# Final RMS norm reworked: squares and weight scaling moved into the last MLP stage, output transposes split by halves between two engines

A Trainium2 kernel in raw Bass, reviewed for correctness before it was run.

## The reference

~~~python
import jax, jax.numpy as jnp
from jax import lax
import numpy as np
D_MODEL = 1024
BATCH = 1
SEQ = 1024
DEPTH = 2
DEC_BATCH = 8
DEC_SEQ = 8
PAST_LEN = 8192
PAGE_SIZE = 128
N_EVEN = (DEPTH + 1) // 2
N_ODD = DEPTH // 2
HG_HEADS = 4
HG_KDIM = 128
HG_VDIM = D_MODEL // 2 // HG_HEADS
HG_QDIM = HG_HEADS * HG_KDIM
HG_WIDTH = HG_HEADS * HG_VDIM
MLA_HEADS = 4
QK_NOPE = 128
QK_ROPE = 64
V_HEAD = 128
Q_LORA = 384
KV_LORA = 256
LAT_DIM = KV_LORA + QK_ROPE
MLA_WIDTH = MLA_HEADS * V_HEAD
MLA_SCALE = (QK_NOPE + QK_ROPE) ** -0.5
ROPE_THETA = 10000.0
Q_BLOCK = 128
NEG_BIG = -1e30
TINY = 1e-30
GLA_HEADS = 4
GLA_KEY = D_MODEL // 2
GLA_VAL = D_MODEL
GLA_HK = GLA_KEY // GLA_HEADS
GLA_HV = GLA_VAL // GLA_HEADS
GATE_RANK = 16
GATE_TAU = 16.0
D_FF = 4 * D_MODEL
CHUNK = 64
EPS = 1e-6
EVEN_SPLIT = [HG_QDIM, HG_QDIM, HG_WIDTH, HG_WIDTH, Q_LORA, KV_LORA, QK_ROPE]
EVEN_COLS = sum(EVEN_SPLIT)
ODD_SPLIT = [GLA_KEY, GLA_KEY, GLA_VAL, GLA_VAL, GATE_RANK]
ODD_COLS = sum(ODD_SPLIT)
kernel_name = 'hybrid_hgrn2_mla_gla_decode_step'
def _split(x, sizes):
    idx = np.cumsum(sizes)[:-1].tolist()
    return jnp.split(x, idx, axis=-1)
def rmsnorm(x, w):
    xf = x.astype(jnp.float32)
    y = xf * lax.rsqrt(jnp.mean(xf * xf, axis=-1, keepdims=True) + EPS)
    return (y * w.astype(jnp.float32)).astype(x.dtype)
def rope(x, pos):
    half = x.shape[-1] // 2
    inv = ROPE_THETA ** (-jnp.arange(half, dtype=jnp.float32) / half)
    ang = pos.astype(jnp.float32)[:, None] * inv[None, :]
    cos = jnp.cos(ang)[:, None, :]
    sin = jnp.sin(ang)[:, None, :]
    x1 = x[..., :half].astype(jnp.float32)
    x2 = x[..., half:].astype(jnp.float32)
    return jnp.concatenate([x1 * cos - x2 * sin, x1 * sin + x2 * cos], axis=-1).astype(x.dtype)
def gated_linear_scan(q, k, v, log_f, s0):
    B, T, H, K = q.shape
    V = v.shape[-1]
    L = min(CHUNK, T)
    n = -(-T // L)
    pad = n * L - T
    def blocks(a):
        a = jnp.pad(a.astype(jnp.float32), ((0, 0), (0, pad), (0, 0), (0, 0)))
        return a.reshape(B, n, L, H, a.shape[-1]).transpose(1, 0, 3, 2, 4)
    qc, kc, vc, gc = blocks(q), blocks(k), blocks(v), blocks(log_f)
    causal = jnp.tril(jnp.ones((L, L), dtype=bool))[:, :, None]
    def step(S, inp):
        qb, kb, vb, gb = inp
        b = jnp.cumsum(gb, axis=2)
        o_inter = jnp.einsum('bhtk,bhkv->bhtv', qb * jnp.exp(b), S)
        diff = b[:, :, :, None, :] - b[:, :, None, :, :]
        decay = jnp.where(causal, jnp.exp(jnp.minimum(diff, 0.0)), 0.0)
        scores = jnp.sum(qb[:, :, :, None, :] * decay * kb[:, :, None, :, :], axis=-1)
        o = o_inter + jnp.einsum('bhts,bhsv->bhtv', scores, vb)
        b_last = b[:, :, -1, :]
        k_dec = kb * jnp.exp(b_last[:, :, None, :] - b)
        S_new = jnp.exp(b_last)[..., None] * S + jnp.einsum('bhsk,bhsv->bhkv', k_dec, vb)
        return S_new, o
    S, o = lax.scan(step, s0.astype(jnp.float32), (qc, kc, vc, gc))
    o = o.transpose(1, 0, 3, 2, 4).reshape(B, n * L, H, V)[:, :T]
    return o.astype(v.dtype), S.astype(s0.dtype)
def hgrn2_mixer(q_raw, f_raw, i_raw, g_raw, lb, norm_w, s0):
    B, T, _ = q_raw.shape
    shp_k = (B, T, HG_HEADS, HG_KDIM)
    z = f_raw.reshape(shp_k).astype(jnp.float32)
    lbh = lb.reshape(HG_HEADS, HG_KDIM).astype(jnp.float32)
    f = lbh + (1.0 - lbh) * jax.nn.sigmoid(z)
    log_f = jnp.log(jnp.maximum(f, TINY))
    k = (1.0 - lbh) * jax.nn.sigmoid(-z)
    q = jax.nn.silu(q_raw.reshape(shp_k)) * (HG_KDIM ** -0.5)
    v = i_raw.reshape(B, T, HG_HEADS, HG_VDIM)
    o, s_new = gated_linear_scan(q, k, v, log_f, s0)
    o = rmsnorm(o, norm_w) * jax.nn.silu(g_raw.reshape(B, T, HG_HEADS, HG_VDIM))
    return o.reshape(B, T, HG_WIDTH), s_new
def mla_attend(q_lat, q_pe, lat, q_pos, k_pos):
    c_kv = lat[..., :KV_LORA]
    k_pe = lat[..., KV_LORA:]
    s = (jnp.einsum('bqhc,bkc->bhqk', q_lat, c_kv, preferred_element_type=jnp.float32)
         + jnp.einsum('bqhr,bkr->bhqk', q_pe, k_pe, preferred_element_type=jnp.float32)) * MLA_SCALE
    s = jnp.where(k_pos[None, :] <= q_pos[:, None], s, NEG_BIG)
    p = jax.nn.softmax(s, axis=-1)
    return jnp.einsum('bhqk,bkc->bqhc', p.astype(lat.dtype), c_kv)
def mla_mixer(c_q, c_kv_raw, k_r, pos, past_lat, q_norm_w, w_uq, kv_norm_w, w_uk, w_uv):
    B, T, _ = c_q.shape
    q = (rmsnorm(c_q, q_norm_w) @ w_uq).reshape(B, T, MLA_HEADS, QK_NOPE + QK_ROPE)
    q_nope = q[..., :QK_NOPE]
    q_pe = rope(q[..., QK_NOPE:], pos)
    c_kv = rmsnorm(c_kv_raw, kv_norm_w)
    k_pe = rope(k_r[:, :, None, :], pos)[:, :, 0, :]
    rows = jnp.concatenate([c_kv, k_pe], axis=-1)
    q_lat = jnp.einsum('bthn,hcn->bthc', q_nope, w_uk)
    if past_lat is None:
        blk = min(Q_BLOCK, T)
        nb = T // blk
        def blockwise(a):
            return a.reshape(B, nb, blk, *a.shape[2:]).swapaxes(0, 1)
        out = lax.map(lambda qs: mla_attend(qs[0], qs[1], rows, qs[2], pos),
                      (blockwise(q_lat), blockwise(q_pe), pos.reshape(nb, blk)))
        out = out.swapaxes(0, 1).reshape(B, T, MLA_HEADS, KV_LORA)
    else:
        lat = jnp.concatenate([past_lat, rows], axis=1)
        k_pos = jnp.arange(lat.shape[1])
        out = mla_attend(q_lat, q_pe, lat, pos, k_pos)
    o = jnp.einsum('bthc,hcv->bthv', out, w_uv)
    return o.reshape(B, T, MLA_WIDTH), rows
def even_mixer(h, pos, past_lat, s0, lb, w_in, hg_norm_w, q_norm_w, w_uq, kv_norm_w, w_uk, w_uv, w_out):
    hq, hf, hi, hg, cq, ckv, kr = _split(h @ w_in, EVEN_SPLIT)
    o_a, s_new = hgrn2_mixer(hq, hf, hi, hg, lb, hg_norm_w, s0)
    o_b, rows = mla_mixer(cq, ckv, kr, pos, past_lat, q_norm_w, w_uq, kv_norm_w, w_uk, w_uv)
    return jnp.concatenate([o_a, o_b], axis=-1) @ w_out, rows, s_new
def gla_mixer(h, s0, w_in, w_a2, b_a, norm_w, w_out):
    B, T, _ = h.shape
    q, k, v, r, a1 = _split(h @ w_in, ODD_SPLIT)
    log_a = jax.nn.log_sigmoid((a1 @ w_a2 + b_a).astype(jnp.float32)) / GATE_TAU
    shp_k = (B, T, GLA_HEADS, GLA_HK)
    o, s_new = gated_linear_scan(q.reshape(shp_k) * (GLA_HK ** -0.5), k.reshape(shp_k),
                                 v.reshape(B, T, GLA_HEADS, GLA_HV), log_a.reshape(shp_k), s0)
    o = rmsnorm(o, norm_w) * jax.nn.silu(r.reshape(B, T, GLA_HEADS, GLA_HV))
    return o.reshape(B, T, GLA_VAL) @ w_out, s_new
def sq_relu_mlp(h, w_up, w_down):
    a = jax.nn.relu(h @ w_up)
    return (a * a) @ w_down
def setup_inputs(seed: int = 0) -> dict:
    key = jax.random.key(seed)
    ks = jax.random.split(key, 25)
    f32 = jnp.float32
    def nrm(k, shape, scale):
        return jax.random.normal(k, shape, f32) * scale
    def gain(k, shape):
        return 1.0 + 0.02 * jax.random.normal(k, shape, f32)
    n_pages = PAST_LEN // PAGE_SIZE
    n_used = DEC_BATCH * n_pages
    n_phys = -(-n_used * 5 // 4)
    page_table = jax.random.permutation(ks[5], n_phys)[:n_used].reshape(DEC_BATCH, n_pages).astype(jnp.int32)
    return {
        'x_prompt': nrm(ks[0], (BATCH, SEQ, D_MODEL), 1.0),
        'x_sample': nrm(ks[1], (DEC_BATCH, DEC_SEQ, D_MODEL), 1.0),
        'cache_mla': nrm(ks[2], (N_EVEN, n_phys, PAGE_SIZE, LAT_DIM), 1.0),
        'state_hgrn': nrm(ks[3], (N_EVEN, DEC_BATCH, HG_HEADS, HG_KDIM, HG_VDIM), 0.5),
        'state_gla': nrm(ks[4], (N_ODD, DEC_BATCH, GLA_HEADS, GLA_HK, GLA_HV), 0.5),
        'page_table': page_table,
        'norm_mix': gain(ks[6], (DEPTH, D_MODEL)),
        'norm_mlp': gain(ks[7], (DEPTH, D_MODEL)),
        'norm_final': gain(ks[8], (D_MODEL,)),
        'w_in_even': nrm(ks[9], (N_EVEN, D_MODEL, EVEN_COLS), D_MODEL ** -0.5),
        'lower_bounds': nrm(ks[10], (N_EVEN, HG_QDIM), 0.5),
        'hgrn_norm': gain(ks[11], (N_EVEN, HG_VDIM)),
        'q_norm': gain(ks[12], (N_EVEN, Q_LORA)),
        'w_uq': nrm(ks[13], (N_EVEN, Q_LORA, MLA_HEADS * (QK_NOPE + QK_ROPE)), Q_LORA ** -0.5),
        'kv_norm': gain(ks[14], (N_EVEN, KV_LORA)),
        'w_uk': nrm(ks[15], (N_EVEN, MLA_HEADS, KV_LORA, QK_NOPE), QK_NOPE ** -0.5),
        'w_uv': nrm(ks[16], (N_EVEN, MLA_HEADS, KV_LORA, V_HEAD), KV_LORA ** -0.5),
        'w_out_even': nrm(ks[17], (N_EVEN, HG_WIDTH + MLA_WIDTH, D_MODEL), (HG_WIDTH + MLA_WIDTH) ** -0.5),
        'w_in_odd': nrm(ks[18], (N_ODD, D_MODEL, ODD_COLS), D_MODEL ** -0.5),
        'w_alpha2': nrm(ks[19], (N_ODD, GATE_RANK, GLA_KEY), GATE_RANK ** -0.5),
        'b_alpha': nrm(ks[20], (N_ODD, GLA_KEY), 0.01),
        'gla_norm': gain(ks[21], (N_ODD, GLA_HV)),
        'w_out_odd': nrm(ks[22], (N_ODD, GLA_VAL, D_MODEL), GLA_VAL ** -0.5),
        'w_up': nrm(ks[23], (DEPTH, D_MODEL, D_FF), D_MODEL ** -0.5),
        'w_down': nrm(ks[24], (DEPTH, D_FF, D_MODEL), D_FF ** -0.5),
    }
def reference(x_prompt, x_sample, cache_mla, state_hgrn, state_gla, page_table, norm_mix, norm_mlp,
              norm_final, w_in_even, lower_bounds, hgrn_norm, q_norm, w_uq, kv_norm, w_uk, w_uv,
              w_out_even, w_in_odd, w_alpha2, b_alpha, gla_norm, w_out_odd, w_up, w_down):
    B, T, _ = x_prompt.shape
    Bd, Td, _ = x_sample.shape
    n_pages = page_table.shape[1]
    past_len = n_pages * PAGE_SIZE
    pos_p = jnp.arange(T)
    pos_s = past_len + jnp.arange(Td)
    p_lb = jax.nn.softmax(lower_bounds.astype(jnp.float32), axis=0)
    lbs = jnp.cumsum(p_lb, axis=0) - p_lb[0]
    zero_hg = jnp.zeros((B, HG_HEADS, HG_KDIM, HG_VDIM), x_prompt.dtype)
    zero_gla = jnp.zeros((B, GLA_HEADS, GLA_HK, GLA_HV), x_prompt.dtype)
    xp, xs = x_prompt, x_sample
    mla_p, mla_s, hg_p, hg_s, gla_p, gla_s = [], [], [], [], [], []
    for layer in range(DEPTH):
        hp = rmsnorm(xp, norm_mix[layer])
        hs = rmsnorm(xs, norm_mix[layer])
        if layer % 2 == 0:
            e = layer // 2
            past = cache_mla[e][page_table].reshape(Bd, past_len, LAT_DIM)
            wts = (lbs[e], w_in_even[e], hgrn_norm[e], q_norm[e], w_uq[e], kv_norm[e],
                   w_uk[e], w_uv[e], w_out_even[e])
            dp, rows_p, sp = even_mixer(hp, pos_p, None, zero_hg, *wts)
            ds, rows_s, ss = even_mixer(hs, pos_s, past, state_hgrn[e], *wts)
            mla_p.append(rows_p)
            mla_s.append(rows_s)
            hg_p.append(sp)
            hg_s.append(ss)
        else:
            o = layer // 2
            wts = (w_in_odd[o], w_alpha2[o], b_alpha[o], gla_norm[o], w_out_odd[o])
            dp, sp = gla_mixer(hp, zero_gla, *wts)
            ds, ss = gla_mixer(hs, state_gla[o], *wts)
            gla_p.append(sp)
            gla_s.append(ss)
        xp = xp + dp
        xs = xs + ds
        xp = xp + sq_relu_mlp(rmsnorm(xp, norm_mlp[layer]), w_up[layer], w_down[layer])
        xs = xs + sq_relu_mlp(rmsnorm(xs, norm_mlp[layer]), w_up[layer], w_down[layer])
    y_prompt = rmsnorm(xp, norm_final)
    y_sample = rmsnorm(xs, norm_final)
    return (y_prompt, y_sample, jnp.stack(mla_p), jnp.stack(mla_s), jnp.stack(hg_p),
            jnp.stack(hg_s), jnp.stack(gla_p), jnp.stack(gla_s))
_drawn_inputs = setup_inputs
def setup_inputs(seed=0):
    import zlib
    import numpy as np
    out = dict(_drawn_inputs(seed))
    spreads = {}
    factors = {'norm_final': 8.93,
     'hgrn_norm': 4.408,
     'q_norm': 8.0,
     'kv_norm': 3.267,
     'b_alpha': 8.0,
     'gla_norm': 27.215,
     'norm_mlp': 2.668}
    for name, (base, spread) in spreads.items():
        noise = np.random.default_rng([zlib.crc32(name.encode()), seed]).standard_normal(out[name].shape)
        drawn = base * np.exp(spread * noise) if base else spread * noise
        out[name] = __import__('jax').numpy.asarray(drawn.astype(out[name].dtype))
    for name, factor in factors.items():
        out[name] = (out[name] * factor).astype(out[name].dtype)
    return out
~~~

## The kernel before

This version passed the check below.

Parts that the change does not touch are left out, as marked.

~~~python
from contextlib import ExitStack
import numpy as np
import concourse.bass as bass
from concourse import mybir
F32 = mybir.dt.float32
F32R = mybir.dt.float32r
I32 = mybir.dt.int32
ACT = mybir.ActivationFunctionType
ALU = mybir.AluOpType
AX = mybir.AxisListType
P = 128
D = 1024
KD = D // P
SEQ = 1024
NB, TS = 8, 8
NS = NB * TS
T = SEQ + NS
HEADS = 4
CHUNKS = [(0, 384), (384, 352), (736, 352)]
NC = len(CHUNKS)
FF = 4096
EVEN_COLS = 2752
ODD_COLS = 3088
Q_LORA, KV_LORA, ROPE = 384, 256, 64
LAT = KV_LORA + ROPE
PAGES = 64
SCALE = (128 + ROPE) ** -0.5
ROPE_THETA = 10000.0
NEG = -1e30
EPS = 1e-6
TINY = 1e-30
GATE_RANK, GATE_TAU = 16, 16.0
LEVELS = [1, 2, 4, 8, 16, 32, 64]
Z_Q, Z_F, Z_I, Z_G, Z_CQ, Z_CKV, Z_KR = 0, 512, 1024, 1536, 2048, 2432, 2688
G_Q, G_K, G_V, G_R, G_A = 0, 512, 1024, 2048, 3072
Z_ROWS = 3072
class Kit:
    pass
class Stage:
# ... lines 40 to 47 left out
    def sb(self, name, shape, dt=F32):
        return self.stack.enter_context(self.nc.sbuf_tensor(f"{self.name}_{name}", shape, dt))
    def ps(self, name, shape, dt=F32):
        return self.stack.enter_context(self.nc.psum_tensor(f"{self.name}_{name}", shape, dt))
    def sem(self, name):
        self.sems.append(self.nc.alloc_semaphore(f"{self.name}_{name}"))
        return self.sems[-1]
    def carried(self, name):
        return self.nc.alloc_semaphore(f"{self.name}_{name}")
# ... lines 57 to 72 left out
def load_stage(nc, K, following):
    TILES = 9
    def rows(tile):
        return P if tile < 8 else NS
    with Stage(nc, "load") as s:
# ... lines 78 to 84 left out
        def fetch(eng, tile):
            src = xp[tile * P:(tile + 1) * P, :] if tile < 8 else xs
            eng.dma_start(xin[0:rows(tile), tile, :], src).then_inc(xin_in[tile], 16)
        @block.sync
        def _(sp):
            fetch(sp, 0)
            for tile in range(2, TILES, 2):
                fetch(sp, tile)
            load_following(sp, K, following, following_in)
            sp.wait_ge(following_in, 16)
        @block.gpsimd
        def _(pool):
            pool.memset(K.ones[:], 1.0)
            pool.memset(K.eps[:], EPS)
            with nc.allow_non_contiguous_dma(reason="a column of each norm weight, once"):
                for n, w in enumerate([K.norm_mix[0], K.norm_mlp[0], K.norm_mix[1], K.norm_mlp[1]]):
                    pool.dma_start(K.norms[:, n, :], w.rearrange("(k p) -> p k", p=P)).then_inc(const_in, 16)
            pool.wait_ge(const_in, 4 * 16)
        @block.tensor
        def _(pe):
            pe.wait_ge(ident_in, 16)
            for tile in range(TILES):
                n, i = rows(tile), tile % 2
                pe.wait_ge(xin_in[tile], 16)
                for half in range(2):
                    if tile >= 2:
                        pe.wait_ge(copied_lo if half == 0 else copied_hi, tile - 1)
                    for k in range(4):
                        c = (4 * half + k) * P
                        last = pe.transpose(tp[2 * i + half][:, k, 0:n], xin[0:n, tile, c:c + P], K.ident[0:n, 0:n])
                    last.then_inc(turned, 1)
            pe.wait_ge(copied_hi, 8)
            keep_running(pe, K, tp[3][:, 0, :], 4)
        def copy_out(eng, copy, half, copied):
            for tile in range(TILES):
                n = rows(tile)
                eng.wait_ge(turned, 2 * tile + half + 1)
                copy(K.xT[:, 4 * half:4 * half + 4, tile * P:tile * P + n], tp[2 * (tile % 2) + half][:, :, 0:n]
                     ).then_inc(copied, 1)
        @block.scalar
        def _(act):
            act.dma_start(K.ident[:], K.c_ident).then_inc(ident_in, 16)
            for tile in range(1, TILES, 2):
                fetch(act, tile)
            copy_out(act, lambda o, x: act.activation(o, x, ACT.Copy), 0, copied_lo)
        @block.vector
        def _(dve):
            copy_out(dve, lambda o, x: dve.tensor_copy(o, x), 1, copied_hi)
def store_stage(nc, K):
    with Stage(nc, "store") as s:
        y, sq = s.sb("y", [P, 4, D]), s.sb("sq", [P, D])
        mean, root, rstd = s.sb("mean", [P, 9]), s.sb("root", [P, 9]), s.sb("rstd", [P, 9])
        weight = s.sb("weight", [P, D])
        tp = [s.ps(f"tp{i}", [P, D]) for i in range(4)]
        weight_in = s.sem("weight_in")
        turned, squared, rooted, inverted, normed = (s.sem(n) for n in ("turned", "squared", "rooted", "inverted", "normed"))
        y_out = [s.sem(f"y_out{i}") for i in range(4)]
        block = s.block()
        yp, ys = K.y_prompt, K.y_sample
        TILES = 9
        def rows(tile):
            return P if tile < 8 else NS
        @block.tensor
        def _(pe):
            for tile in range(TILES):
                if tile >= 4:
                    pe.wait_ge(normed, tile - 3)
                for k in range(KD):
                    last = pe.transpose(tp[tile % 4][0:rows(tile), k * P:(k + 1) * P],
                                        K.xT[:, k, tile * P:tile * P + rows(tile)], K.ident[:])
                last.then_inc(turned, 1)
        @block.scalar
        def _(act):
            for tile in range(TILES):
                n = rows(tile)
                act.wait_ge(turned, tile + 1)
                if tile:
                    act.wait_ge(squared, tile)
                act.activation(sq[0:n], tp[tile % 4][0:n], ACT.Square, accum_out=mean[0:n, tile:tile + 1]).then_inc(squared, 1)
                act.wait_ge(squared, tile + 1)
                act.activation(root[0:n, tile:tile + 1], mean[0:n, tile:tile + 1], ACT.Sqrt, scale=1.0 / D,
                               bias=K.eps[0:n, 0:1]).then_inc(rooted, 1)
        @block.vector
        def _(dve):
            dve.wait_ge(weight_in, 16)
            for tile in range(TILES):
                n = rows(tile)
                dve.wait_ge(rooted, tile + 1)
                dve.reciprocal(rstd[0:n, tile:tile + 1], root[0:n, tile:tile + 1]).then_inc(inverted, 1)
                dve.wait_ge(inverted, tile + 1)
                if tile >= 4:
                    dve.wait_ge(y_out[tile % 4], 16 * (tile // 4))
                dve.scalar_tensor_tensor(out=y[0:n, tile % 4, :], in0=tp[tile % 4][0:n], scalar=rstd[0:n, tile:tile + 1],
                                         in1=weight[0:n, :], op0=ALU.mult, op1=ALU.mult).then_inc(normed, 1)
        @block.sync
        def _(sp):
            sp.dma_start(weight[:], K.norm_final.rearrange("(a d) -> a d", a=1).broadcast_to([P, D])).then_inc(weight_in, 16)
            for tile in range(TILES):
                sp.wait_ge(normed, tile + 1)
                dst = yp[tile * P:(tile + 1) * P, :] if tile < 8 else ys
                sp.dma_start(dst, y[0:rows(tile), tile % 4, :]).then_inc(y_out[tile % 4], 16)
            for i in range(4):
                sp.wait_ge(y_out[i], 16 * ((TILES + 3 - i) // 4))
class Norm:
    SUMS = [(0, 512), (512, 512), (1024, NS)]
    REST = KD - 1
    def __init__(self, s, K, sq, own=None):
        self.K, self.sq, self.own = K, sq, own
        self.rstd = s.sb("rstd", [P, T])
        self.psum = [s.ps("sum0", [P, 512]), s.ps("sum1", [P, 512])]
        self.squared, self.added = s.sem("squared"), s.sem("added")
        self.mean_in, self.logged, self.rstd_ready = s.sem("mean_in"), s.sem("logged"), s.sem("rstd_ready")
    def act_square(self, act):
        act.activation(self.sq, self.K.xT[:, self.REST, :], ACT.Square).then_inc(self.squared, 1)
    def dve_add(self, dve):
        dve.wait_ge(self.squared, 1)
        dve.tensor_tensor(self.K.acc[:], self.K.acc[:], self.sq, ALU.add).then_inc(self.added, 1)
    def pe(self, pe, parts):
        if self.own is None:
            pe.wait_ge(self.added, 1)
        else:
            pe.wait_ge(self.own.added, KD - 1)
        for c in parts:
            t0, tn = self.SUMS[c]
            if c == 2:
                pe.wait_ge(self.logged, 1)
            out = self.psum[c % 2][:, 0:tn]
            pe.matmul(out, self.K.ones[:], self.K.acc[:, t0:t0 + tn], start=True, stop=True).then_inc(self.mean_in, 1)
    def act_rstd(self, act):
        for c, (t0, tn) in enumerate(self.SUMS):
            act.wait_ge(self.mean_in, c + 1)
            act.activation(self.rstd[:, t0:t0 + tn], self.psum[c % 2][:, 0:tn], ACT.Ln,
                           scale=1.0 / D, bias=self.K.eps[:, 0:1]).then_inc(self.logged, 1)
        act.wait_ge(self.logged, len(self.SUMS))
        act.activation(self.rstd[:], self.rstd[:], ACT.Exp, scale=-0.5).then_inc(self.rstd_ready, 1)
class SquaresAhead:
    def __init__(self, s, K, sq):
        self.K, self.sq = K, sq
        self.squared, self.added = s.sem("ahead_squared"), s.sem("ahead_added")
    def square(self, act, k):
        if k >= 3:
            act.wait_ge(self.added, k - 2)
        out = self.sq[:, k % 2, :] if k else self.K.acc[:]
        act.activation(out, self.K.xT[:, k, :], ACT.Square).then_inc(self.squared, 1)
    def add(self, dve, k):
        dve.wait_ge(self.squared, k + 1)
        if k >= 2:
            dve.wait_ge(self.added, k - 1)
        dve.tensor_tensor(self.K.acc[:], self.K.acc[:], self.sq[:, k % 2, :], ALU.add).then_inc(self.added, 1)
def split_x(K, norm, x_hi, x_lo):
    def high(act, k, done):
        act.activation(x_hi[:, k, :], K.xT[:, k, :], ACT.Copy, scale=K.norms[:, norm, k:k + 1]).then_inc(done, 1)
    def low(dve, k, done):
        dve.scalar_tensor_tensor(out=x_lo[:, k, :], in0=K.xT[:, k, :], scalar=K.norms[:, norm, k:k + 1],
                                 in1=r32(x_hi[:, k, :]), op0=ALU.mult, op1=ALU.subtract).then_inc(done, 1)
    return high, low
class FirstWeights:
    def __init__(self, s, raw, w_hi, w_lo, hi_done, lo_done):
        self.views, self.hi_done, self.lo_done = (raw, w_hi, w_lo), hi_done, lo_done
        self.half_hi, self.half_lo = s.sem("half_hi"), s.sem("half_lo")
    def half(self, i):
        return [v[:, i * 512:(i + 1) * 512] for v in self.views]
    def high(self, act, i):
        raw, hi, _ = self.half(i)
        act.activation(hi, raw, ACT.Copy).then_inc((self.half_hi, self.hi_done)[i], 1)
    def low(self, dve, i):
        raw, hi, lo = self.half(i)
        dve.wait_ge((self.half_hi, self.hi_done)[i], 1)
        dve.tensor_tensor(lo, raw, r32(hi), ALU.subtract).then_inc((self.half_lo, self.lo_done)[i], 1)
def load_following(sp, K, following, done):
    sp.dma_start(K.first[:].rearrange("p (k n) -> p k n", n=P), following).then_inc(done, 16)
def high_first(pe, bank, chunks, w_hi, w_lo, x_hi, x_lo, k, first, xhi_done, xlo_done):
    if k == 0:
# ... lines 258 to 272 left out
def first_two_groups(pe, bank, w, x_hi, x_lo, first, xhi_done, xlo_done, summed, norm):
    LAG = 3
    SUMS_AT, LAST_SUM_AT = (5, 7) if norm.own is None else (7, 7)
# ... lines 276 to 295 left out
def mlp_stage(nc, K, name, norm, w_up, w_down, following):
    UP, DOWN = 4, KD
    blocks = FF // (UP * P)
    with Stage(nc, name) as s:
# ... lines 300 to 321 left out
        TILES = UP + DOWN // 2
        UPC, DNC = UP * NC, DOWN * NC
# ... lines 324 to 331 left out
        def _(sp):
            def load(j, t):
# ... lines 334 to 337 left out
                else:
                    src = down_v[:, bass.ds(j * UP, UP), (t - UP) * 256:(t - UP + 1) * 256]
                    dst = raw[i].rearrange("p (f n) -> p f n", f=UP)
                sp.dma_start(dst, src).then_inc(raw_in[i], 16)
            def body(j, first=False):
                for t in range(TILES):
                    if not (first and t < 2):
# ... lines 345 to 350 left out
            if following is not None:
                sp.wait_ge(lo_done, blocks * TILES - 1)
                load_following(sp, K, following, following_in)
                sp.wait_ge(following_in, 16)
        @block.scalar
        def _(act):
            def split(j, t, first=False):
# ... lines 358 to 360 left out
                act.activation(w_hi[:, t % 2, :], raw[t % 2], ACT.Copy).then_inc(hi_done, 1)
            def square(j, u):
                for c, (t0, tn) in enumerate(CHUNKS):
                    m = u * NC + c
                    act.wait_ge(up_out, j * UPC + (m + 1))
                    act.wait_ge(alo_done, j * UPC + (m + 1))
                    act.activation(act2[:, m % 2, 0:tn], relu[:, m % 2, 0:tn], ACT.Square).then_inc(squared, 1)
                    act.wait_ge(squared, j * UPC + (m + 1))
                    act.activation(a_hi[:, u, t0:t0 + tn], act2[:, m % 2, 0:tn], ACT.Copy).then_inc(ahi_done, 1)
            def body(j, first=False):
                for t in range(TILES):
                    if 2 <= t < 2 + UP and not first:
# ... lines 373 to 375 left out
                    if 2 <= t < 2 + UP and first:
                        square(j, t - 2)
            first_tile.high(act, 0)
            for k in range(KD):
                if k == 2:
                    first_tile.high(act, 1)
                if k == 3:
                    split(0, 1, True)
                if k == 6:
                    n.act_square(act)
                high(act, k, xhi_done)
            n.act_rstd(act)
            body(0, True)
            with act.Fori(1, blocks) as j:
                body(j)
            if following is not None:
                for k in range(KD - 1):
                    act.wait_ge(down_out, 6 + (blocks - 1) * DNC + NC * (k + 1))
                    ahead.square(act, k)
        @block.gpsimd
        def _(pool):
            def split(j, t):
                pool.wait_ge(hi_done, j * TILES + (t + 1))
                pool.tensor_tensor(w_lo[:, t % 2, :], raw[t % 2], r32(w_hi[:, t % 2, :]),
                                   ALU.subtract).then_inc(lo_done, 1)
            pool.wait_ge(lo_done, 1)
            split(0, 1)
            for t in range(2, TILES):
                split(0, t)
            with pool.Fori(1, blocks) as j:
                for t in range(TILES):
                    split(j, t)
        @block.vector
        def _(dve):
# ... lines 410 to 419 left out
            def low(j, m):
                u, (t0, tn) = m // NC, CHUNKS[m % NC]
                dve.wait_ge(ahi_done, j * UPC + (m + 1))
                dve.tensor_tensor(a_lo[:, u, t0:t0 + tn], act2[:, m % 2, 0:tn], r32(a_hi[:, u, t0:t0 + tn]),
                                  ALU.subtract).then_inc(alo_done, 1)
            def body(j, final=False):
                for m in range(UPC):
                    u, (t0, tn) = m // NC, CHUNKS[m % NC]
                    dve.wait_ge(up_summed, j * UPC + (m + 1))
                    dve.scalar_tensor_tensor(out=relu[:, m % 2, 0:tn], in0=bank[u % 2][m % NC][:, 0:tn], scalar=0.0,
                                             in1=rstd[:, t0:t0 + tn], op0=ALU.max, op1=ALU.mult).then_inc(up_out, 1)
                    if m:
                        low(j, m - 1)
                low(j, UPC - 1)
                for d in range(DOWN):
                    for c, (t0, tn) in enumerate(CHUNKS):
                        dve.wait_ge(down_summed, j * DNC + (d * NC + c + 1))
                        dve.tensor_tensor(K.xT[:, d, t0:t0 + tn], K.xT[:, d, t0:t0 + tn], bank[d % 2][c][:, 0:tn],
                                          ALU.add).then_inc(down_out, 1)
                        n_added = 2 * (d - 5) + c + 1
                        if final and d >= 5 and c < 2:
                            ahead.add(dve, n_added)
            with dve.Fori(0, blocks - 1) as j:
                body(j)
            body(blocks - 1, following is not None)
        @block.tensor
        def _(pe):
            pe.sem_inc(down_out, 6)
            def up(j, u):
                i = u % 2
                w = [w[:, i, :].rearrange("p (k n) -> p k n", k=KD) for w in (w_hi, w_lo)]
                pe.wait_ge(lo_done, j * TILES + (u + 1))
                for c, (t0, tn) in enumerate(CHUNKS):
                    if u < 2:
                        pe.wait_ge(down_out, j * DNC + (NC * u + c + 1))
                    else:
                        pe.wait_ge(up_out, j * UPC + (NC * (u - 2) + c + 1))
                    for k in range(KD):
                        last = mm3(pe, bank[i][c][:, 0:tn], w[0][:, k, :], w[1][:, k, :],
                                   x_hi[:, k, t0:t0 + tn], x_lo[:, k, t0:t0 + tn], k == 0, k == KD - 1)
                    last.then_inc(up_summed, 1)
            def down(j, d):
# ... lines 462 to 465 left out
                for c in range(NC):
                    if d < 2:
                        pe.wait_ge(up_out, j * UPC + (NC * (UP - 2 + d) + c + 1))
                    else:
                        pe.wait_ge(down_out, j * DNC + (NC * (d - 2) + c + 7))
                    if d == 0:
                        if c == 0:
# ... lines 473 to 502 left out
def even_stage(nc, K, M, following):
    GROUPS = [("q", i) for i in range(HEADS)] + [("cq", i) for i in range(3)] + [("ckv", i) for i in range(2)] + [("kr", 0)]
    GROUPS += [(kind, i) for kind in "fig" for i in range(HEADS)]
    N = len(GROUPS)
    BASE = dict(q=Z_Q, f=Z_F, i=Z_I, g=Z_G, cq=Z_CQ, ckv=Z_CKV, kr=Z_KR)
    at = {name: g for g, name in enumerate(GROUPS)}
    LATENT = range(at["cq", 0], at["kr", 0] + 1)
    STORED = [g for g in range(N) if g not in LATENT]
    SUM_Q, SUM_KV = at["ckv", 0], at["f", 0]
    FORM_Q, FORM_KV = at["ckv", 1], at["f", 1]
    def column(g):
        return BASE[GROUPS[g][0]] + GROUPS[g][1] * P
    with Stage(nc, "even") as s:
# ... lines 516 to 539 left out
        LATENTS = dict(q=(0, 3, Q_LORA, norm_q), kv=(3, 2, KV_LORA, norm_kv))
# ... lines 541 to 543 left out
        def _(sp):
# ... lines 545 to 559 left out
            for g in range(2, N + 2):
# ... lines 561 to 563 left out
                if g == 4:
                    for dst, src in ((M.cos, K.c_cos), (M.sin, K.c_sin), (M.rot, K.c_rot), (M.diag, K.c_causal)):
                        sp.dma_start(dst[:], src).then_inc(const_in, 16)
                    sp.dma_start(M.w_uq[:], K.w_uq[0].rearrange("(k p) (h n) -> p k h n", p=P, h=HEADS)).then_inc(const_in, 16)
                    sp.dma_start(M.wuk[:], K.w_uk[0].rearrange("h (k p) n -> p (h k) n", p=P)).then_inc(const_in, 16)
                    for k in range(2):
                        sp.dma_start(M.wuv[:, k, :, :], K.w_uv[0][:, k * P:(k + 1) * P, :].rearrange("h p v -> p h v")
                                     ).then_inc(const_in, 16)
                if g == N:
                    sp.wait_ge(lo_done, (N + 1) // 2 * 2 - 1)
                    load_following(sp, K, following, following_in)
                store(g - 2)
            sp.wait_ge(saved, 16)
            sp.wait_ge(const_in, 16 * 8)
            sp.wait_ge(following_in, 16)
        @block.scalar
        def _(act):
# ... lines 581 to 589 left out
            def squares(n, name):
                slot, count, _, _ = LATENTS[name]
                for k in range(count):
# ... lines 593 to 597 left out
                    out = sq[:, k % 2, :] if k else sums[n]
                    act.activation(out, K.xT[:, slot + k, :], ACT.Square).then_inc(lat_squared, 1)
            def root(n, name):
                _, _, size, _ = LATENTS[name]
                for c, (t0, tn) in enumerate(Norm.SUMS):
                    act.wait_ge(lat_mean, 3 * n + c + 1)
                    act.activation(sums[n][:, t0:t0 + tn], norm.psum[c % 2][:, 0:tn], ACT.Ln, scale=1.0 / size,
                                   bias=K.eps[:, 0:1]).then_inc(lat_logged, 1)
                act.wait_ge(lat_logged, 3 * n + 3)
                act.activation(sums[n], sums[n], ACT.Exp, scale=-0.5).then_inc(lat_rstd, 1)
            first.high(act, 0)
            for k in range(KD):
# ... lines 610 to 631 left out
        def _(dve):
# ... lines 633 to 641 left out
            def evacuate(g, c):
# ... lines 643 to 652 left out
                dve.wait_ge(summed, 3 * g + c + 1)
                dve.tensor_tensor(dst, bank[g % 2][c][:, 0:tn], rstd[:, t0:t0 + tn], ALU.mult).then_inc(evacuated, 1)
            def add_squares(n, name):
                _, count, _, _ = LATENTS[name]
                for k in range(1, count):
                    dve.wait_ge(lat_squared, 3 * n + k + 1)
                    if k == 2:
                        dve.wait_ge(lat_added, 1)
                    dve.tensor_tensor(sums[n], sums[n], sq[:, k % 2, :], ALU.add).then_inc(lat_added, 1)
            def normalise(n, name):
                slot, count, _, weight = LATENTS[name]
                dve.wait_ge(lat_rstd, n + 1)
                dve.wait_ge(weight_in, 48)
                for k in range(count):
                    dve.scalar_tensor_tensor(out=K.xT[:, slot + k, :], in0=K.xT[:, slot + k, :], scalar=weight[:, k:k + 1],
# ... lines 668 to 680 left out
        def _(pool):
            with nc.allow_non_contiguous_dma(reason="a column of each norm weight, once"):
                pool.dma_start(norm_q[:], K.q_norm[0].rearrange("(k p) -> p k", p=P)).then_inc(weight_in, 16)
                pool.dma_start(norm_kv[:], K.kv_norm[0].rearrange("(k p) -> p k", p=P)).then_inc(weight_in, 16)
                pool.dma_start(M.lb[:, 0, :], K.lower_bounds[0].rearrange("(h p) -> p h", p=P)).then_inc(weight_in, 16)
            def split(g):
                i = g % 2
# ... lines 688 to 693 left out
        def _(pe):
# ... lines 695 to 697 left out
            def group(g):
                i = g % 2
                pe.wait_ge(lo_done, g + 1)
                for c, (t0, tn) in enumerate(CHUNKS):
# ... lines 702 to 705 left out
                    last.then_inc(summed, 1)
            def mean(n, name):
                pe.wait_ge(lat_added, (2, 3)[n])
                if n == 0:
# ... lines 710 to 724 left out
def latent_stage(nc, K, M):
    RB = 8
# ... lines 727 to 738 left out
    USES = banks_in_order()
# ... lines 740 to 745 left out
    with Stage(nc, "latent") as s:
# ... lines 747 to 862 left out
        def _(act):
# ... lines 864 to 872 left out
            for name, reader in USES:
                if reader == "A":
                    copies(act, copy, name, read_act)
                if name == ("v", 3):
                    act.wait_ge(row_in, 32)
                    act.activation(hk, logf, ACT.Sigmoid, scale=-1.0).then_inc(sig_made, 1)
                    act.wait_ge(sig_made, 1)
                    act.activation(logf, logf, ACT.Sigmoid).then_inc(sig_made, 1)
# ... lines 881 to 893 left out
        def _(dve):
# ... lines 895 to 907 left out
            def lower_bounds():
                lb = M.lb
                dve.wait_ge(lb_made, 2)
                dve.reciprocal(lb[:, 0, :], lb[:, 2, :]).then_inc(lb_made, 1)
                dve.wait_ge(lb_made, 3)
                dve.tensor_tensor(lb[:, 1, :], lb[:, 2, :], lb[:, 0, :], ALU.mult).then_inc(lb_made, 1)
# ... lines 914 to 944 left out
def prompt_attention_stage(nc, K, M):
    TILES = [(h, qt) for h in range(HEADS) for qt in (range(8) if h % 2 == 0 else range(7, -1, -1))]
    N = len(TILES)
    HALF = 512
    SUM_AT = 6
# ... lines 950 to 953 left out
    with Stage(nc, "pattn") as s:
# ... lines 955 to 959 left out
        S = [s.ps(f"S{i}", [P, SEQ]) for i in range(2)]
        PT = s.ps("PT", [P, 8, P])
        O = [s.ps(f"O{i}", [P, 512]) for i in range(2)]
# ... lines 963 to 974 left out
        def _(sp):
            sp.dma_start(pages[:], K.page_table.broadcast_to([P, NB * PAGES])).then_inc(table_in, 16)
            sp.dma_start(unit[:], K.c_unit).then_inc(table_in, 16)
            sp.dma_start(K.xT[:, 7, :], K.c_starts).then_inc(starts_in, 16)
            sp.dma_start(K.rows_prompt.rearrange("(i p) c -> p i c", p=P), M.rows[:]).then_inc(rows_out, 16)
            sp.dma_start(K.rows_sample, M.rows_new[:]).then_inc(rows_out, 16)
            for h in range(HEADS):
# ... lines 982 to 1127 left out
def even_mix_stage(nc, K, M):
    Q = HEADS * TS
    GR, BL = 4, 4
    STEPS = NB * PAGES // (GR * BL)
    PER = STEPS // NB
    GROUPS = STEPS * GR
    RING = 12
    KT = 4
    UNITS = 10
    ACT_UNITS, DVE_UNITS = (0, 2, 4, 5, 7, 8, 9), (1, 3, 6)
    FORMS = (0, 1, 2, 2, 3, 4)
    ROWF = BL * LAT
    place = [(n % 2) * 2 + n // 2 for n in range(BL)]
    C = SEQ // P
    L, LS, UC = len(LEVELS) + 1, 4, 4
    SLOTS = 2 * STEPS // HEADS
    LEAD = 4
    VALUES_AT = 5
# ... lines 1146 to 1172 left out
    USES = banks_in_order()
# ... lines 1174 to 1182 left out
    with Stage(nc, "mix") as s:
# ... lines 1184 to 1206 left out
        KB = [s.ps(f"KB{i}", [P, 512]) for i in range(KT)]
        S, O, HB = s.ps("S", [P, 512]), s.ps("O", [P, 512]), s.ps("HB", [P, C, P])
# ... lines 1209 to 1902 left out
def odd_stage(nc, K, G, following):
    GROUPS = [("R", 0), ("R", 1), ("A", 0), ("R", 2), ("R", 3), ("R", 4)]
# ... lines 1905 to 1907 left out
    N = len(GROUPS)
    BASE = dict(Q=G_Q, K=G_K, V=G_V, R=G_R, A=G_A)
    at = {name: g for g, name in enumerate(GROUPS)}
    GATE = at["A", 0]
    LOGITS_AFTER = GATE + 1
    ZB, DB = 6, 4
    FORMS = len(LEVELS) + 2
    K_DEC, Q_DEC = len(LEVELS), len(LEVELS) + 1
    LS = 4
# ... lines 1917 to 1936 left out
    with Stage(nc, "odd") as s:
# ... lines 1938 to 2081 left out
        def _(dve):
# ... lines 2083 to 2121 left out
            def scale(h, n):
# ... lines 2123 to 2129 left out
                if n == Q_DEC:
                    C = SEQ // P
# ... lines 2132 to 2208 left out
def gla_stage(nc, K, G):
    VC = 2
    V = VC * P
    C = SEQ // P
    L, LS = len(LEVELS) + 1, 4
    ITEMS, FB, RB = L + 1, G.FB, 5
    K_DEC, Q_DEC = len(LEVELS), len(LEVELS) + 1
    UC = 512 // V
    SLOTS = L
# ... lines 2218 to 2247 left out
    USES = banks_in_order()
# ... lines 2249 to 2254 left out
    with Stage(nc, "gla") as s:
# ... lines 2256 to 2265 left out
        HB, PB = s.ps("HB", [P, C, P]), s.ps("PB", [P, 512])
# ... lines 2267 to 2510 left out
        def _(act):
# ... lines 2512 to 2556 left out
            def roots(h):
# ... lines 2558 to 2563 left out
                wait_read(act, ("m", h, NC - 1))
                act.activation(rstd[:], rstd[:], ACT.Exp, scale=-0.5).then_inc(rstd_out, 1)
            for p in range(HEADS + 1):
                for i in range(SLOTS):
# ... lines 2568 to 2580 left out
        def _(dve):
            def keep(h, li):
                dve.wait_ge(paired, L * h + li + 1)
                a_h = a[:, h % 2, :, :]
# ... lines 2585 to 2636 left out
            def normalise(h):
# ... lines 2638 to 2640 left out
                for c in range(VC):
                    dve.scalar_tensor_tensor(out=o_of(h)[:, c, :], in0=o_of(h)[:, c, :], scalar=w_norm[:, c:c + 1],
                                             in1=rstd[:], op0=ALU.mult, op1=ALU.mult).then_inc(normed, 1)
            def apply_gate(h):
                dve.wait_ge(gate_made, h + 1)
                for c in range(VC):
                    dve.wait_ge(normed, VC * h + c + 1)
                    dve.tensor_tensor(K.xT[:, VC * h + c, :], o_of(h)[:, c, :], gate_of(h)[:, c, :], ALU.mult).then_inc(final, 1)
            def sum_last_squares():
# ... lines 2650 to 2666 left out
def even_out_stage(nc, K, M, following):
    N, GR = KD, 4
    Q = HEADS * TS
    SLOT = [0, 1, 2, 7, 3, 4, 5, 6]
    ORDER = [(0, 0), (0, 1), (0, 2), (1, 0), (1, 1), (1, 2)]
    def count(g, c):
        return ORDER.index((g, c)) + 1 if g < 2 else 3 * g + c + 1
    with Stage(nc, "evenout") as s:
# ... lines 2675 to 2684 left out
        A, B = s.ps("A", [P, 512]), s.ps("B", [P, 512])
# ... lines 2686 to 2728 left out
        def _(act):
# ... lines 2730 to 2738 left out
            act.wait_ge(merged, 2)
            act.activation(weight[:], part[:], ACT.Exp, scale=SCALE).then_inc(weighed, 1)
            high(1)
            first.high(act, 1)
# ... lines 2743 to 2765 left out
        def _(dve):
# ... lines 2767 to 2776 left out
            dve.tensor_tensor(part[:].rearrange("b (j q) -> b j q", q=Q), maxima,
                              top[:].unsqueeze(1).broadcast_to([NB, GR + 1, Q]), ALU.subtract).then_inc(merged, 1)
            first.low(dve, 0)
            low(0)
            dve.wait_ge(weighed, 1)
            dve.tensor_tensor(part[:], weight[:], last[:, 1, :], ALU.mult).then_inc(merged, 1)
            dve.wait_ge(merged, 3)
            dve.tensor_reduce(total[:, 0, :], part[:].rearrange("b (j q) -> b q j", q=Q), AX.X, ALU.add).then_inc(merged, 1)
            dve.wait_ge(merged, 4)
            dve.reciprocal(total[:, 1, :], total[:, 0, :]).then_inc(weighed, 1)
            dve.wait_ge(weighed, 2)
            dve.tensor_tensor(weight[:].rearrange("b (j q) -> b j q", q=Q), weight[:].rearrange("b (j q) -> b j q", q=Q),
                              total[:, 1:2, :].broadcast_to([NB, GR + 1, Q]), ALU.mult).then_inc(weighed, 1)
            low(1)
            first.low(dve, 1)
# ... lines 2792 to 2795 left out
            dve.tensor_tensor(sel[:], M.fold[:].unsqueeze(1).broadcast_to([P, NB, Q]),
                              share[:].unsqueeze(2).broadcast_to([P, NB, Q]), ALU.mult).then_inc(shared, 1)
            low(2)
            dve.wait_ge(pn_turned, 1)
# ... lines 2800 to 2820 left out
        def _(pe):
# ... lines 2822 to 2840 left out
            pe.transpose(A[0:NB, 256:256 + P], M.den[:, ends], K.ident[:])
            pe.transpose(A[0:NB, 256 + P:256 + P + Q], M.den_new[:], K.ident[0:Q, 0:Q]).then_inc(last_turned, 1)
            keep_running(pe, K, B, 5)
            early(0, 0)
            pe.wait_ge(weighed, 3)
            pe.wait_ge(last_out, 1)
            pe.transpose(A[:, 0:NB], weight[:, 0:P], K.ident[0:NB, 0:NB])
            pe.transpose(A[0:Q, 256:256 + NB], weight[:, P:P + Q], K.ident[0:NB, 0:NB]).then_inc(back_turned, 1)
            early(0, 1)
            pe.wait_ge(pn_shared, 1)
# ... lines 2851 to 2896 left out
def odd_out_stage(nc, K, G, following):
    N, VC, LAST = KD, 2, 6
    V = VC * P
    with Stage(nc, "oddout") as s:
# ... lines 2901 to 2944 left out
        def _(act):
# ... lines 2946 to 2967 left out
            act.wait_ge(logged, NC)
            act.activation(G.rstd[:], G.rstd[:], ACT.Exp, scale=-0.5).then_inc(rstd_out, 1)
            for k in range(5, KD):
                high(k)
# ... lines 2972 to 2977 left out
        def _(dve):
# ... lines 2979 to 2981 left out
            def normalise(c):
                dve.scalar_tensor_tensor(out=o[:, c, :], in0=o[:, c, :], scalar=G.w_norm[:, c:c + 1],
                                         in1=G.rstd[:], op0=ALU.mult, op1=ALU.mult).then_inc(normed, 1)
            def gate(c):
                dve.wait_ge(normed, c + 1)
                dve.tensor_tensor(K.xT[:, LAST + c, :], o[:, c, :], G.last_gate[:, c, :], ALU.mult).then_inc(final, 1)
            rest, sq = slice(512, SEQ), G.last_sq
            dve.tensor_tensor(sq[:, 0, rest], sq[:, 0, rest], sq[:, 1, rest], ALU.add).then_inc(o_summed, 1)
            first.low(dve, 0)
            low(0)
# ... lines 2992 to 3012 left out
        def _(pe):
# ... lines 3014 to 3022 left out
            LAG, MEANS_AT = 2, 1
# ... lines 3024 to 3052 left out
def first_mixers(nc, K, between, following):
    with ExitStack() as stack:
        M = Kit()
        def keep(on, name, shape, dt=F32):
            return on.enter_context(nc.sbuf_tensor(f"mla_{name}", shape, dt))
# ... lines 3058 to 3081 left out
def second_mixer(nc, K, between, following):
    with ExitStack() as stack:
        G = Kit()
        def keep(name, shape, dt=F32):
            return stack.enter_context(nc.sbuf_tensor(f"gla_{name}", shape, dt))
        G.FB = 8
        G.f, G.starts = keep("f", [P, G.FB, T]), keep("starts", [P, T])
        G.last_dec, G.own = keep("last_dec", [P, HEADS, SEQ // P + NB]), keep("own", [NS, NB])
        L = len(LEVELS) + 1
        G.levels = G.starts[:, 0:L * P].bitcast(I32).rearrange("p (l t) -> p l t", l=L)
        G.w_norm, G.rstd = keep("w_norm", [P, 2]), keep("rstd", [P, T])
        G.last_gate, G.last_sq, G.last_o = (G.f[:, i:i + 2, :] for i in (0, 2, 4))
        odd_stage(nc, K, G, between)
        gla_stage(nc, K, G)
        odd_out_stage(nc, K, G, following)
def program(nc, K):
    with ExitStack() as stack:
        def keep(name, shape, dt=F32):
            return stack.enter_context(nc.sbuf_tensor(name, shape, dt))
        K.xT = keep("xT", [P, KD, T])
        K.ident, K.ones = keep("ident", [P, P]), keep("ones", [P, P])
        K.norms, K.eps = keep("norms", [P, 4, KD]), keep("eps", [P, 1])
        K.first, K.acc = keep("first", [P, KD * P]), keep("acc", [P, T])
        def columns(w):
            return w[:, 0:P].rearrange("(k p) n -> p k n", p=P)
        even_in, even_out, odd_out = K.w_in_even[0], K.w_out_even[0], K.w_out_odd[0]
        odd_in = K.w_in_odd[0][:, G_R:G_R + P]
        load_stage(nc, K, columns(even_in))
        first_mixers(nc, K, columns(even_out), columns(K.w_up[0]))
        mlp_stage(nc, K, "mlp0", 1, K.w_up[0], K.w_down[0], columns(odd_in))
        second_mixer(nc, K, columns(odd_out), columns(K.w_up[1]))
        mlp_stage(nc, K, "mlp1", 3, K.w_up[1], K.w_down[1], None)
        store_stage(nc, K)
def constants():
    f = np.float32
    pos = np.concatenate([np.arange(SEQ)] + [PAGES * P + np.arange(TS)] * NB)
    inv = (ROPE_THETA ** (-np.arange(ROPE // 2) / (ROPE // 2))).astype(f)
    ang = (pos.astype(f)[None, :] * inv[:, None]).astype(np.float64)
    cos = np.tile(np.cos(ang), (4, 1)).astype(f)
    sin = np.tile(np.concatenate([-np.sin(ang), np.sin(ang)]), (2, 1)).astype(f)
# ... lines 3122 to 3137 left out
OUTPUTS = dict(y_prompt=(1, SEQ, D), y_sample=(NB, TS, D), mla_rows_prompt=(1, 1, SEQ, LAT),
# ... lines 3139 to 3141 left out
def bind(nc, a, o):
    K = Kit()
# ... lines 3144 to 3154 left out
    K.z = nc.dram_tensor("projections", [Z_ROWS, T], F32, kind="Internal").ap()
    K.mix = nc.dram_tensor("mixed", [D, T], F32, kind="Internal").ap()
    K.forms = nc.dram_tensor("forms", [HEADS, len(LEVELS) + 2, P, T], F32, kind="Internal").ap()
    K.x_save = nc.dram_tensor("residual", [P, KD, T], F32, kind="Internal").ap()
# ... lines 3159 to 3164 left out
def kernel(**inputs):
# ... lines 3166 to 3169 left out
    a = {n[3:]: nc.dram_tensor(n, x.shape, mybir.dt.from_np(x.dtype), kind="ExternalInput").ap()
         for n, x in arrays.items()}
    o = {n: nc.dram_tensor(f"out_{n}", shape, F32, kind="ExternalOutput").ap() for n, shape in OUTPUTS.items()}
# ... lines 3173 to 3176 left out
~~~

## The change

The store stage used to transpose each token tile, square it, take the root and scale it in one serial chain. The new version has the second MLP stage sum the squares of feature slots 0 to 6 as each is finished, and multiply those slots by the final norm's weight in place. The store stage then adds only the last slot, gets all nine columns of means from small matmuls, and evacuates each transposed tile with the Scalar engine on one half and the Vector engine on the other. Every output tile has its own place in `y`, so no store has to finish before a place is used again.

~~~diff
--- before.py
+++ after.py
@@ -96,11 +96,11 @@
         def _(pool):
             pool.memset(K.ones[:], 1.0)
             pool.memset(K.eps[:], EPS)
             with nc.allow_non_contiguous_dma(reason="a column of each norm weight, once"):
-                for n, w in enumerate([K.norm_mix[0], K.norm_mlp[0], K.norm_mix[1], K.norm_mlp[1]]):
+                for n, w in enumerate([K.norm_mix[0], K.norm_mlp[0], K.norm_mix[1], K.norm_mlp[1], K.norm_final]):
                     pool.dma_start(K.norms[:, n, :], w.rearrange("(k p) -> p k", p=P)).then_inc(const_in, 16)
-            pool.wait_ge(const_in, 4 * 16)
+            pool.wait_ge(const_in, 5 * 16)
         @block.tensor
         def _(pe):
             pe.wait_ge(ident_in, 16)
             for tile in range(TILES):
@@ -130,62 +130,77 @@
         @block.vector
         def _(dve):
             copy_out(dve, lambda o, x: dve.tensor_copy(o, x), 1, copied_hi)
 def store_stage(nc, K):
+    REST, TILES, RING, HALF = KD - 1, 9, 3, D // 2
     with Stage(nc, "store") as s:
-        y, sq = s.sb("y", [P, 4, D]), s.sb("sq", [P, D])
-        mean, root, rstd = s.sb("mean", [P, 9]), s.sb("root", [P, 9]), s.sb("rstd", [P, 9])
-        weight = s.sb("weight", [P, D])
-        tp = [s.ps(f"tp{i}", [P, D]) for i in range(4)]
-        weight_in = s.sem("weight_in")
-        turned, squared, rooted, inverted, normed = (s.sem(n) for n in ("turned", "squared", "rooted", "inverted", "normed"))
-        y_out = [s.sem(f"y_out{i}") for i in range(4)]
+        y, sq, row = s.sb("y", [P, TILES, D]), s.sb("sq", [P, T]), s.sb("row", [P, T])
+        root, rstd = s.sb("root", [P, TILES]), s.sb("rstd", [P, TILES])
+        tp = [[s.ps(f"tp{i}{half}", [P, HALF]) for half in range(2)] for i in range(RING)]
+        mean = s.ps("mean", [P, TILES])
+        scaled, squared, added, mean_in = (s.sem(n) for n in ("scaled", "squared", "added", "mean_in"))
+        rooted, inverted, turned, y_out = (s.sem(n) for n in ("rooted", "inverted", "turned", "y_out"))
+        normed = [s.sem("normed_lo"), s.sem("normed_hi")]
         block = s.block()
         yp, ys = K.y_prompt, K.y_sample
-        TILES = 9
         def rows(tile):
             return P if tile < 8 else NS
         @block.tensor
         def _(pe):
             for tile in range(TILES):
-                if tile >= 4:
-                    pe.wait_ge(normed, tile - 3)
-                for k in range(KD):
-                    last = pe.transpose(tp[tile % 4][0:rows(tile), k * P:(k + 1) * P],
-                                        K.xT[:, k, tile * P:tile * P + rows(tile)], K.ident[:])
-                last.then_inc(turned, 1)
+                t = slice(tile * P, tile * P + rows(tile))
+                for half in range(2):
+                    if tile >= RING:
+                        pe.wait_ge(normed[half], tile - RING + 1)
+                    for k in range(KD // 2 * half, KD // 2 * half + KD // 2):
+                        if k == REST and tile == 0:
+                            pe.wait_ge(scaled, 1)
+                        src = row[:, t] if k == REST else K.xT[:, k, t]
+                        c = k % (KD // 2) * P
+                        last = pe.transpose(tp[tile % RING][half][0:rows(tile), c:c + P], src, K.ident[:])
+                    last.then_inc(turned, 1)
+                if tile == RING - 1:
+                    pe.wait_ge(added, 1)
+                    for n in range(TILES):
+                        last = pe.matmul(mean[0:rows(n), n:n + 1], K.acc[:, n * P:n * P + rows(n)], K.ones[:, 0:1],
+                                         start=True, stop=True)
+                    last.then_inc(mean_in, 1)
         @block.scalar
         def _(act):
+            act.activation(sq[:], K.xT[:, REST, :], ACT.Square).then_inc(squared, 1)
+            act.activation(root[:, 0:1], K.eps[:], ACT.Sqrt).then_inc(rooted, 1)
+            act.wait_ge(mean_in, 1)
+            act.wait_ge(rooted, 1)
+            act.activation(root[:, 0:8], mean[:, 0:8], ACT.Sqrt, scale=1.0 / D, bias=K.eps[:, 0:1])
+            act.activation(root[0:NS, 8:9], mean[0:NS, 8:9], ACT.Sqrt, scale=1.0 / D, bias=K.eps[0:NS, 0:1]).then_inc(rooted, 1)
+            act.wait_ge(inverted, 1)
             for tile in range(TILES):
                 n = rows(tile)
-                act.wait_ge(turned, tile + 1)
-                if tile:
-                    act.wait_ge(squared, tile)
-                act.activation(sq[0:n], tp[tile % 4][0:n], ACT.Square, accum_out=mean[0:n, tile:tile + 1]).then_inc(squared, 1)
-                act.wait_ge(squared, tile + 1)
-                act.activation(root[0:n, tile:tile + 1], mean[0:n, tile:tile + 1], ACT.Sqrt, scale=1.0 / D,
-                               bias=K.eps[0:n, 0:1]).then_inc(rooted, 1)
+                act.wait_ge(turned, 2 * tile + 1)
+                act.activation(y[0:n, tile, 0:HALF], tp[tile % RING][0][0:n], ACT.Copy,
+                               scale=rstd[0:n, tile:tile + 1]).then_inc(normed[0], 1)
         @block.vector
         def _(dve):
-            dve.wait_ge(weight_in, 16)
+            dve.tensor_scalar(row[:], K.xT[:, REST, :], K.norms[:, 4, REST:KD], 0.0, ALU.mult, ALU.add).then_inc(scaled, 1)
+            dve.wait_ge(squared, 1)
+            dve.tensor_tensor(K.acc[:], K.acc[:], sq[:], ALU.add).then_inc(added, 1)
+            dve.wait_ge(rooted, 2)
+            dve.reciprocal(rstd[:, 0:8], root[:, 0:8])
+            dve.reciprocal(rstd[0:NS, 8:9], root[0:NS, 8:9]).then_inc(inverted, 1)
+            dve.wait_ge(inverted, 1)
             for tile in range(TILES):
                 n = rows(tile)
-                dve.wait_ge(rooted, tile + 1)
-                dve.reciprocal(rstd[0:n, tile:tile + 1], root[0:n, tile:tile + 1]).then_inc(inverted, 1)
-                dve.wait_ge(inverted, tile + 1)
-                if tile >= 4:
-                    dve.wait_ge(y_out[tile % 4], 16 * (tile // 4))
-                dve.scalar_tensor_tensor(out=y[0:n, tile % 4, :], in0=tp[tile % 4][0:n], scalar=rstd[0:n, tile:tile + 1],
-                                         in1=weight[0:n, :], op0=ALU.mult, op1=ALU.mult).then_inc(normed, 1)
+                dve.wait_ge(turned, 2 * tile + 2)
+                dve.tensor_scalar(y[0:n, tile, HALF:D], tp[tile % RING][1][0:n], rstd[0:n, tile:tile + 1], 0.0,
+                                  ALU.mult, ALU.add).then_inc(normed[1], 1)
         @block.sync
         def _(sp):
-            sp.dma_start(weight[:], K.norm_final.rearrange("(a d) -> a d", a=1).broadcast_to([P, D])).then_inc(weight_in, 16)
             for tile in range(TILES):
-                sp.wait_ge(normed, tile + 1)
+                for half in range(2):
+                    sp.wait_ge(normed[half], tile + 1)
                 dst = yp[tile * P:(tile + 1) * P, :] if tile < 8 else ys
-                sp.dma_start(dst, y[0:rows(tile), tile % 4, :]).then_inc(y_out[tile % 4], 16)
-            for i in range(4):
-                sp.wait_ge(y_out[i], 16 * ((TILES + 3 - i) // 4))
+                sp.dma_start(dst, y[0:rows(tile), tile, :]).then_inc(y_out, 16)
+            sp.wait_ge(y_out, 16 * TILES)
 class Norm:
     SUMS = [(0, 512), (512, 512), (1024, NS)]
     REST = KD - 1
     def __init__(self, s, K, sq, own=None):
@@ -387,12 +402,14 @@
             n.act_rstd(act)
             body(0, True)
             with act.Fori(1, blocks) as j:
                 body(j)
-            if following is not None:
-                for k in range(KD - 1):
-                    act.wait_ge(down_out, 6 + (blocks - 1) * DNC + NC * (k + 1))
-                    ahead.square(act, k)
+            for k in range(KD - 1):
+                act.wait_ge(down_out, 6 + (blocks - 1) * DNC + NC * (k + 1))
+                ahead.square(act, k)
+                if following is None:
+                    act.wait_ge(ahead.squared, k + 1)
+                    act.activation(K.xT[:, k, :], K.xT[:, k, :], ACT.Copy, scale=K.norms[:, 4, k:k + 1])
         @block.gpsimd
         def _(pool):
             def split(j, t):
                 pool.wait_ge(hi_done, j * TILES + (t + 1))
@@ -440,9 +457,9 @@
                         if final and d >= 5 and c < 2:
                             ahead.add(dve, n_added)
             with dve.Fori(0, blocks - 1) as j:
                 body(j)
-            body(blocks - 1, following is not None)
+            body(blocks - 1, True)
         @block.tensor
         def _(pe):
             pe.sem_inc(down_out, 6)
             def up(j, u):
@@ -3099,9 +3116,9 @@
         def keep(name, shape, dt=F32):
             return stack.enter_context(nc.sbuf_tensor(name, shape, dt))
         K.xT = keep("xT", [P, KD, T])
         K.ident, K.ones = keep("ident", [P, P]), keep("ones", [P, P])
-        K.norms, K.eps = keep("norms", [P, 4, KD]), keep("eps", [P, 1])
+        K.norms, K.eps = keep("norms", [P, 5, KD]), keep("eps", [P, 1])
         K.first, K.acc = keep("first", [P, KD * P]), keep("acc", [P, T])
         def columns(w):
             return w[:, 0:P].rearrange("(k p) n -> p k n", p=P)
         even_in, even_out, odd_out = K.w_in_even[0], K.w_out_even[0], K.w_out_odd[0]
~~~

## The check

The check is the build for the chip, then a run in the instruction-level simulator with its race detector on. The run must end, and the outputs must be finite and agree with the reference within bounds. The ways it can end:

A. it passes
B. a data race: two accesses to the same memory (SBUF, PSUM or DRAM) that nothing orders, a PSUM bank conflict among them
C. a semaphore race: a wait that different increments can meet, or an increment or clear that is not ordered with a wait and can change what the wait sees
D. deadlock or hang: instructions wait on each other for ever, whether the build finds the cycle, the simulator stops, or the run times out
E. NaN or inf turns up in an output or on the way
F. wrong values: finite, but they differ from the reference by more than the check allows
G. a read of memory that was never written or still holds another tile's data, or an access out of bounds
H. the build refuses the kernel: no space, an operand or instruction that the hardware rules do not allow, or a check of the builder such as low-precision accumulation
I. the chip stops the program with an error

## The review, before the run

**In-place scaling of `K.xT` (most at risk).** In `mlp1` the Scalar engine waits `down_out >= 6 + 7*24 + 3*(k+1)`. That covers all three residual adds of slot `k` in the last block. `ahead.square(ack, k)` in effect reads the unscaled slot, and `act.wait_ge(ahead.squared, k + 1)` comes before the Copy overwrites it. The sum is therefore of unscaled squares.

Besides those residual adds, the other readers of slots 0 to 6 of `xT` in that stage are the splits into `x_hi` and `x_lo` at its start. The Vector engine's own later `down_out` increments, and the PE's waits on the splits, put these first. Slot 7 is not scaled here; the store stage makes `row` for it. The `following is None` test keeps `mlp0` unscaled.

**Squares ahead in `mlp1`.** `n_added` takes 1 to 6 over `d` = 5, 6, 7 with `c` = 0, 1. `add(6)` needs `squared >= 7`. `square(6)` needs `added >= 4`, reached at `d=6, c=1`, and `down_out >= 195`, reached at the end of `d=6`. There is no cycle, and `mlp0` already runs the same sequence. The extra Copy only delays the Scalar engine.

The construction of `ahead` is not shown. If it were made only when `following` is given, the build would fail. Nothing visible suggests that.

**Stage boundary.** The last Copy has no increment, so PE reads of `xT` in the store stage rest on the boundary. `load_stage` already rests on it: the PE waits `copied_hi` only to 8 of 9, and `K.ones` is set by a memset with no increment.

**PSUM.** Six `[P, 512]` fp32 tiles are six banks, and `mean` goes in a seventh. Scalar reads half 0, Vector reads half 1, so they use different banks. The PE reuses a slot at tile `t` after `normed[half] >= t - 2`, which means tile `t - 3` was read.

The nine mean matmuls share one bank with `start=True`. By the Trainium skill's PSUM page a start clears only the written-bits and leaves earlier columns' data; none of these columns accumulates later.

**Store-stage semaphores.**
- `turned` gets 18 increments from the PE; waits are `2*tile + 1` and `2*tile + 2`.
- `rooted` gets 1 from the table warm-up and 1 from the roots. The Scalar engine waits 1 before rewriting `root[:, 0:1]`, and the Vector engine waits 2.
- `inverted` gets 1, waited by both readers of `rstd`.
- `scaled`, `squared`, `added` and `mean_in` get 1 each.
- `y_out` is waited only at its full total, 144, so sharing one semaphore among nine DMAs is sound.

The roots and the reciprocals each put their increment only on the second instruction of a pair. In-order completion on one engine covers the first.

**Deadlock.** PE tiles 0 to 2 need no evacuation, only `scaled`. The PE then needs `added`, which depends on the Scalar square and the Vector add. Means, roots and reciprocals follow, and evacuation frees tile 3. No engine waits on its own later work.

**Values and shapes.** `matmul(mean[0:n], acc[:, tokens], ones[:, 0:1])` gives each token's sum over partitions, with the token on the output partition. That is the layout a per-partition `rstd` needs. `scale=1.0 / D` and eps match the reference.

`norms[:, 4, k]` is loaded by `(k p) -> p k`, the feature order of `xT`. `const_in` waits 80 for five DMAs. Tile 8 uses 64 rows throughout: `mean`, `root`, `rstd`, `y` and the store. Rows 64 to 127 of column 8 are never read. Multiplying by the weight before `rstd` changes only rounding.

**Space.** `y` takes 36 KiB per partition, in a stage that otherwise holds `xT` (34 KiB) and little else. `K.norms` grows by 32 bytes for the whole program, which matters only if a large stage is full to within that.

**Least trust:** the in-place Copy on `K.xT` in the tail of `mlp_stage`, together with the unseen construction of `ahead`.

Chances: A 88%, B 4%, C 1%, D 1%, E 1%, F 1%, G 1%, H 3%, I 0%.

Forecast: A

## The result

The version passed the check. It also gave the right result on a Trainium2 chip.

## Which parts matter

Each of these was run through the same check:

- the change without its part at lines 391 to 394 (from `if following is not None:`) of the kernel before: deadlocked ("DeadlockException: Deadlock detected! / simulate(): machine quiescent with 31 timeline(s) still parked — deadlock: /   core 0 I-20469: parked on SemWait { wait: SyncWait { sync_type: semaphore, id: 103, ant_name: Some("mlp1_ahead_squared"), wait_mode: sem_ge_imm, wait_value: Some(2), wait_reg: None }, receive_overhead_ns: 7 }")

## Why

**Squares and adds in `mlp1` must be switched on together.** This is the one place decided by a run with a part left out.

- In code order, the Scalar engine's tail comes after its `Fori(1, blocks)`. It calls `ahead.square(act, k)` for k = 0 to 6, and these calls are the only increments of `ahead.squared` in the printed code (the stage's own `squared` is another semaphore).
- Later in the text, the Vector engine's last body, `body(blocks - 1, True)`, calls `ahead.add(dve, n_added)` from `d = 5`, `c = 0` on. There `n_added` is 2·0 + 0 + 1 = 1, and `add` waits `squared >= 2`.
- With the old `if following is not None:` left around the Scalar tail, `mlp1` has `following` None, so no square is issued while the adds remain. The run stopped at "mlp1_ahead_squared" with "wait_value: Some(2)". That is the wait of `add(1)`: the Vector engine waits for the Scalar engine, which has no such instruction left.

In the full change the counts close. `blocks` is 8 and `DNC` is 24, so `square(6)` waits `down_out >= 6 + 168 + 21 = 195`, reached at the end of `d = 6`. It also waits `added >= 4`, reached at `d = 6`, `c = 1`. `add(6)` then finds `squared` at 7.

**Scaling in place.** Each slot is squared first. Then come `act.wait_ge(ahead.squared, k + 1)` and the Copy with `scale=K.norms[:, 4, k:k + 1]`. With the Copy placed before the square, the mean would be of weighted values and the outputs would be wrong (not run). Slot 7 is not scaled here; the store stage scales it into `row` and squares the unscaled slot.

The last Copies have no increment. The order between them and the transposes rests on the stage boundary, whose code is left out. The check's race detector accepted it.

**PSUM space and banks.** The old stage held four `[P, D]` tiles, two banks each, so all eight banks. Three pairs of `[P, HALF]` take six banks and `mean` a seventh. Keeping a ring of four would have needed nine (not run). The two evacuating engines read different halves, hence different banks, which matters because the Trainium skill's PSUM page says two engines on one bank and quadrant at the same time collide, reads included.

Reuse is ordered by `pe.wait_ge(normed[half], tile - RING + 1)`, with one semaphore per half. A single shared counter could have been met by the other engine's half (not run).

**Nine means in one bank.** Every matmul has `start=True`, but the same page says a start clears only written-bits and leaves data. No column accumulates later, so earlier columns stand.

**The short tile.** Column 8 of `mean` is written on 64 rows only. The root and the reciprocal are therefore split into `[:, 0:8]` and `[0:NS, 8:9]`. One instruction over all 128 rows and nine columns would have read PSUM that this stage never wrote (not run).

**Roots, reciprocals and stores.** `rooted` gets one increment from the warm-up and one from the roots, so the Vector engine's wait for 2 means the roots are done. Only the second instruction of each pair increments; the first rests on in-order completion on its engine, which the race detector accepted. `y` has nine places, and `y_out` is waited only at 16·9 = 144, so no intermediate value of a shared DMA semaphore is trusted.

**What is not settled.** No run shows whether the wait between square and Copy, or the wait on `rooted` before `root` is rewritten, is needed for correctness. No timing is shown.

## On a chip

A simulator pass leaves open what the chip does; the skill pages on PSUM and on the Vector engine describe a PSUM collision, and a stale read where one engine reads what it just wrote, on silicon. Here that is narrowed by the reported run: this version also gave the right result on a Trainium2 chip, though nothing shown says how many runs were made.

## The review in hindsight

The forecast was right. The deciding step was the count of squares against adds: "`add(6)` needs `squared >= 7`. `square(6)` needs `added >= 4`", with `down_out >= 195` worked out from eight blocks of 24. Together with the check that squares read the unscaled slot, it closed the riskiest part of the change.

The doubt about the construction of `ahead` was fairly left open, since those lines are not printed. The later deadlock message names "mlp1_ahead_squared" in a run where `following` is None, so that object is made for both MLP stages.

Two small flaws are real. It quotes `ahead.square(ack, k)` where the code has `act`. It also checks the new tail as a finished sequence, without saying that the two dropped conditions, one on the Scalar engine and one in `body(blocks - 1, True)`, stand or fall together. The run with a part left out shows one direction, adds without squares; the other, squares without adds, would by the code park at `square(3)`, which waits `added >= 1` (not run).

## What to carry to other kernels

When a condition around a producer on one engine is changed, find the consumer on the other engine and change its condition with it; the run with only the consumer enabled parked on the consumer's first wait for the missing producer. When two engines share the evacuation of a matmul result and nothing orders one's reads after the other's, count the banks, give each engine its own bank (or at least its own quadrant), and have the writer wait for each, here with a separate semaphore for each. Where several single matmuls share a bank with a start flag each, check that nothing accumulates into an earlier one's columns after a later start, since a start clears the bank's written-bits and not the data, and that any other engine's access to the same bank and quadrant is ordered against them.
